# Transformer block stack with four attention types over 256 rows

A Trainium2 kernel in Tile, and a series of changes to it. Each change is traced through the code, then its result is given.

The kernel traces two Python generators, one per block of 128 rows, and steps them in turn with `t == 1` five steps behind `t == 0`. `Weights.get` loads each weight piece once for `t == 0`, splits it into `whi` and `wlo`, and keeps it in `made` until `t == 1` pops it, so a ring slot is held until the matmuls of both blocks have read it. The tensor engine accumulates three products per piece in PSUM, and the scalar and vector engines evacuate, normalise and split the results. Side generators such as `ffn_hidden` and `mla_heads` are advanced at their spawn and then once per step, so their work falls between the weight matmuls. Stage pools, `mlac` apart, and the extra weight slots `rawx` and `wringx` take turns in the same SBUF bytes; slots and data dependencies order the engines.

## The inputs

The reference program's inputs, by name, type and shape:

~~~text
x: float32 [1, 256, 1024]
norm1_w: float32 [1, 1024]
w_in: float32 [1, 1024, 6656]
q_norm_w: float32 [1, 64]
k_norm_w: float32 [1, 64]
w_ret_out: float32 [1, 1024, 1024]
w_moba_out: float32 [1, 512, 1024]
w_o: float32 [1, 1024, 1024]
norm2_w: float32 [1, 1024]
w_ffn_gate: float32 [1, 1024, 2816]
w_ffn_up: float32 [1, 1024, 2816]
w_ffn_down: float32 [1, 2816, 1024]
p_2: float32 [2, 1, 256, 256]
ffn1_w_in_2: float32 [2, 1024, 5632]
ffn1_w_out_2: float32 [2, 2816, 1024]
ffn2_w_in_2: float32 [2, 1024, 5632]
ffn2_w_out_2: float32 [2, 2816, 1024]
ln_g_2: float32 [2, 4, 1024]
ln_b_2: float32 [2, 4, 1024]
ple_w_gate_2: float32 [2, 1024, 1024]
ple_b_gate_2: float32 [2, 1024]
ple_w_proj_2: float32 [2, 256, 1024]
fox_w_in_2: float32 [1, 1024, 3088]
fox_b_f_2: float32 [1, 16]
fox_w_o_2: float32 [1, 1024, 1024]
mla_w_dq_2: float32 [1, 1024, 384]
mla_q_norm_2: float32 [1, 384]
mla_w_uq_2: float32 [1, 384, 16, 192]
mla_w_o_2: float32 [1, 2048, 1024]
kv_w_down_2: float32 [1024, 320]
kv_norm_2: float32 [256]
kv_w_up_2: float32 [256, 16, 256]
~~~

## The kernel

This version passes the check below.

~~~python
import math
from contextlib import ExitStack
import numpy as np
import concourse.bass as bass
import concourse.tile as tile
from concourse import bacc, mybir
from concourse._compat import with_exitstack
F32 = mybir.dt.float32
F32R = mybir.dt.float32r
BF16 = mybir.dt.bfloat16
AF = mybir.ActivationFunctionType
ALU = mybir.AluOpType
AX = mybir.AxisListType
PSUM = bass.MemoryType.PSUM
P = 128
D = 1024
S = 256
HID = 2816
NCH = HID // 256
ALPHA = (2 * 2) ** 0.25
NEG = -1e30
LAG = 5
RMS_LAG = 3
WARM = 0
W_BUFS = 8
RAW_BUFS = 3
W_EXTRA = 4
RAW_EXTRA = 2
class Weights:
    def __init__(self, nc, flat, raw, ring):
        self.nc, self.flat, self.raw, self.ring = nc, flat, raw, ring
        self.layout = {k: [] for k in flat}
        self.offset = {k: 0 for k in flat}
        self.made, self.count = {}, [0, 0]
        self.extra = None
    def get(self, t, key, kts, c0, n):
        i = self.count[t]
        self.count[t] += 1
        if t == 1:
            what, hi, lo = self.made.pop(i)
            assert what == (key, tuple(kts), c0, n)
            return hi, lo
        nc, w = self.nc, len(kts) * n
        assert w <= 1024
        off = self.offset[key]
        self.offset[key] = off + P * w
        self.layout[key].append((tuple(kts), c0, n))
        rawp, ring = self.raw, self.ring
        if self.extra is not None:
            rawp = self.extra[0] if i % (RAW_BUFS + RAW_EXTRA) < RAW_EXTRA else rawp
            ring = self.extra[1] if i % (W_BUFS + W_EXTRA) * W_EXTRA % (W_BUFS + W_EXTRA) < W_EXTRA else ring
        raw = rawp.tile([P, 1024], F32, tag="raw", name=f"raw{i}")
        hi = ring.tile([P, 1024], F32R, tag="whi", name=f"whi{i}")
        lo = ring.tile([P, 1024], F32R, tag="wlo", name=f"wlo{i}")
        nc.sync.dma_start(raw[:, :w], self.flat[key][off : off + P * w].rearrange("(p c) -> p c", p=P))
        nc.scalar.copy(hi[:, :w], raw[:, :w])
        for c in (slice(0, w // 2), slice(w // 2, w)):
            nc.vector.tensor_sub(lo[:, c], raw[:, c], hi[:, c].bitcast(F32))
        hi3 = hi[:, :w].rearrange("p (k n) -> p k n", k=len(kts))
        lo3 = lo[:, :w].rearrange("p (k n) -> p k n", k=len(kts))
        self.made[i] = ((key, tuple(kts), c0, n), hi3, lo3)
        return hi3, lo3
class Program:
    def __init__(self, ctx, tc, io, flat):
        self.tc, self.nc, self.io = tc, tc.nc, io
        pool = lambda name, bufs, **k: ctx.enter_context(tc.tile_pool(name=name, bufs=bufs, **k))
        self.const = pool("const", 1)
        self.resid = pool("resid", 1)
        self.xtp = pool("xtp", 4)
        self.tp = pool("tp", 6)
        self.gbp = pool("gbp", 3)
        self.work = pool("work", 5)
        self.small = pool("small", 8)
        self.mmp = pool("mmp", 2, space=PSUM)
        self.trp = pool("trp", 2, space=PSUM)
        self.accp = pool("accp", 2, space=PSUM)
        self.W = Weights(tc.nc, flat, pool("raw", RAW_BUFS), pool("wring", W_BUFS))
        self.bcache = {}
        self.sh = {}
        self.n = 0
        self.main = [self.run(0), self.run(1)]
        self.sides = [[], []]
        self.narrow = False
        self.after = None
        self.stage = self.extra = None
    def constants(self):
        nc, io = self.nc, self.io
        self.ident = self.const.tile([P, P], F32, name="ident")
        nc.sync.dma_start(self.ident, io["ident"])
        warm = self.work.tile([P, 1024], BF16, tag="w", name="warm")[:, :512]
        nc.vector.memset(warm, 0.0)
        bank = self.tr_bank()
        for _ in range(WARM):
            nc.tensor.matmul(bank, warm[:, :P], warm, start=True, stop=True)
        self.normw = self.const.tile([P, 2, 8], F32, name="normw")
        nc.sync.dma_start(self.normw, io["norm_w"])
        self.mhalf = self.const.tile([P, 8], F32, name="mhalf")
        nc.vector.memset(self.mhalf, -0.5)
    def mask_constants(self):
        nc, io = self.nc, self.io
        self.identb = self.const.tile([P, P], BF16, name="identb")
        nc.vector.tensor_copy(self.identb, self.ident)
        self.maskb = self.const.tile([P, 512], BF16, name="maskb")
        mf = self.wt("mf")
        nc.sync.dma_start(mf, io["mask"])
        nc.vector.tensor_copy(self.maskb, mf)
    def step(self, t):
        try:
            next(self.main[t])
        except StopIteration:
            return False
        for g in list(self.sides[t]):
            self.advance(t, g)
        return True
    def advance(self, t, g):
        try:
            next(g)
        except StopIteration:
            self.sides[t].remove(g)
    def spawn(self, t, g):
        self.sides[t].append(g)
        self.advance(t, g)
        return g
    def join(self, t, g):
        while g in self.sides[t]:
            yield
    def idle(self, n):
        for _ in range(n):
            yield
    def open_stage(self, **pools):
        if self.extra is not None:
            self.extra.close()
            self.extra = self.W.extra = None
        self.stage = self.stage or ExitStack()
        enter = lambda name, bufs: self.stage.enter_context(self.tc.tile_pool(name=name, bufs=bufs, side="right"))
        return [enter(name, bufs) for name, bufs in pools.items()]
    def close_stage(self):
        self.stage.close()
        self.stage = None
        self.open_extra()
    def open_extra(self):
        self.extra = ExitStack()
        enter = lambda name, bufs: self.extra.enter_context(self.tc.tile_pool(name=name, bufs=bufs))
        self.W.extra = [enter("rawx", RAW_EXTRA), enter("wringx", W_EXTRA)]
    def wt(self, name, pool=None, tag="w", w=512, **k):
        self.n += 1
        return (pool or self.work).tile([P, w], F32, tag=tag, name=f"{name}{self.n}", **k)
    def sm(self, name, shape):
        self.n += 1
        return self.small.tile([P] + list(shape), F32, tag="s%d" % int(np.prod(shape)), name=f"{name}{self.n}")
    def mm_bank(self):
        self.n += 1
        return self.mmp.tile([P, 512], F32, tag="mm", name=f"mm{self.n}")
    def tr_bank(self):
        self.n += 1
        return self.trp.tile([P, 512], F32, tag="tr", name=f"tr{self.n}")
    def acc_bank(self, t):
        self.n += 1
        return self.accp.tile([P, 512], F32, tag=f"acc{t}", name=f"acc{self.n}")
    def bcast(self, t, name, ap, w=D):
        if t == 0:
            g = self.gbp.tile([P, D], F32, tag="gb", name=f"gb_{name}")[:, :w]
            if self.after is not None:
                self.nc.gpsimd.tensor_copy(g[:, :1], self.after)
            self.nc.scalar.dma_start(g, ap.partition_broadcast(P))
            self.bcache[name] = g
            return g
        return self.bcache.pop(name)
    def rsqrt(self, v, n, scale, eps):
        u = self.sm("u", [n])
        self.nc.vector.tensor_scalar(u, v, scale, eps, op0=ALU.mult, op1=ALU.add)
        r = self.sm("rs", [n])
        self.nc.gpsimd.tensor_tensor(r, u, self.mhalf[:, :n], op=ALU.pow)
        return r
    def pair(self, t, nk, kind="T"):
        self.n += 1
        pool = self.xtp if kind == "X" else self.tp
        return tuple(
            pool.tile([P, 4, P], F32R, tag=f"{kind}{t}", name=f"{kind}{w}{t}_{self.n}")[:, :nk] for w in ("hi", "lo")
        )
    def split(self, dst, ps, nk):
        ps3 = ps[:, : nk * P].rearrange("p (k n) -> p k n", k=nk)
        hi, lo = dst
        self.nc.scalar.copy(hi, ps3)
        self.nc.vector.tensor_sub(lo, ps3, hi.bitcast(F32))
        return dst
    def to_tr(self, src, nk):
        tr = self.tr_bank()
        for k in range(nk):
            self.nc.tensor.transpose(tr[:, k * P : (k + 1) * P], src[:, k * P : (k + 1) * P], self.ident)
        return tr
    def transpose_split(self, t, src, nk, kind="T"):
        return self.split(self.pair(t, nk, kind), self.to_tr(src, nk), nk)
    def gemm(self, t, out, xT, xks, key, kts, c0, n, start, stop):
        whi, wlo = self.W.get(t, key, kts, c0, n)
        for j, k in enumerate(xks):
            xhi, xlo = xT[k // 4]
            a = xhi[:, k % 4, :]
            b = xlo[:, k % 4, :]
            s, e = start and j == 0, stop and j == len(xks) - 1
            self.nc.tensor.matmul(out, a, whi[:, j, :], start=s, stop=False)
            self.nc.tensor.matmul(out, a, wlo[:, j, :], start=False, stop=False)
            self.nc.tensor.matmul(out, b, whi[:, j, :], start=False, stop=e)
    def full(self, t, out, xT, nk, key, c0, n, step=2):
        for k0 in range(0, nk, step):
            ks = list(range(k0, min(nk, k0 + step)))
            self.gemm(t, out, xT, ks, key, ks, c0, n, k0 == 0, ks[-1] == nk - 1)
            yield
    def partial(self, t, accs, xT, nk, key, k0, first, last):
        for n in range(2):
            if accs[n] is None:
                accs[n] = self.acc_bank(t)
            for q in range(0, nk, 2):
                self.gemm(t, accs[n], xT, [q, q + 1], key, [k0 + q, k0 + q + 1], n * 512, 512,
                          first and q == 0, last and q == nk - 2)
                yield
    def rms(self, t, x):
        ss = self.sm("ss", [2])
        for n, c in enumerate(self.halves(x)):
            self.nc.scalar.activation(self.wt("sq"), c, AF.Square, accum_out=ss[:, n : n + 1])
        s1 = self.sm("s1", [1])
        self.nc.vector.tensor_add(s1, ss[:, 0:1], ss[:, 1:2])
        return self.rsqrt(s1, 1, 1.0 / D, 1e-6)
    def scaled_T(self, t, x, w):
        out = []
        for n, c in enumerate(self.halves(x)):
            tr = self.to_tr(c, 4)
            hi, lo = self.pair(t, 4, "X")
            for k in range(4):
                ps, wk = tr[:, k * P : (k + 1) * P], w[:, 4 * n + k : 4 * n + k + 1]
                self.nc.scalar.activation(hi[:, k, :], ps, AF.Copy, scale=wk)
                self.nc.vector.scalar_tensor_tensor(
                    lo[:, k, :], ps, wk, hi[:, k, :].bitcast(F32), op0=ALU.mult, op1=ALU.subtract
                )
            out.append((hi, lo))
        return out
    def x_T(self, t, halves):
        return [self.transpose_split(t, h, 4, "X") for h in halves]
    def halves(self, x):
        return [x[:, n * 512 : (n + 1) * 512] for n in range(2)]
    def layer_norm(self, t, x, i, j, accs=None, alpha=1.0, eps=1e-5, final=False, ss=None):
        nc = self.nc
        g = self.bcast(t, f"g{i}{j}", self.io["ln_g"][i, j])
        b = self.bcast(t, f"b{i}{j}", self.io["ln_b"][i, j])
        if accs is not None:
            ss = self.sm("ss", [2])
            for n, c in enumerate(self.halves(x)):
                nc.vector.scalar_tensor_tensor(
                    c, c, alpha, accs[n], op0=ALU.mult, op1=ALU.add, accum_out=ss[:, n : n + 1]
                )
        nm = self.sm("nm", [1])
        nc.vector.tensor_scalar(nm, ss[:, 0:1], ss[:, 1:2], -1.0 / D, op0=ALU.add, op1=ALU.mult)
        vs = self.sm("vs", [2])
        for n, c in enumerate(self.halves(x)):
            nc.scalar.activation(self.wt("sq"), c, AF.Square, bias=nm, accum_out=vs[:, n : n + 1])
        yield
        v = self.sm("v", [1])
        nc.vector.tensor_add(v, vs[:, 0:1], vs[:, 1:2])
        rs = self.rsqrt(v, 1, 1.0 / D, eps)
        for n in range(2):
            c = slice(n * 512, (n + 1) * 512)
            nc.vector.scalar_tensor_tensor(x[:, c], x[:, c], nm, g[:, c], op0=ALU.add, op1=ALU.mult)
            if n == 0:
                yield
            nc.vector.scalar_tensor_tensor(x[:, c], x[:, c], rs, b[:, c], op0=ALU.mult, op1=ALU.add)
            if final:
                nc.scalar.dma_start(self.io["out"][t * P : (t + 1) * P, c], x[:, c])
            yield
    def row_rms(self, c, w, g):
        nc = self.nc
        sq = self.wt("sq")
        ss = self.sm("ss", [1])
        nc.scalar.activation(sq[:, :w], c[:, :w], AF.Square, accum_out=ss)
        rs = self.rsqrt(ss, 1, 1.0 / w, 1e-6)
        n = self.wt("n")
        nc.vector.scalar_tensor_tensor(n[:, :w], c[:, :w], rs, g, op0=ALU.mult, op1=ALU.mult)
        return n
    def ffn_hidden(self, t, ps, rs, out):
        nc = self.nc
        s = self.wt("sl")[:, :256]
        h = self.wt("hs", tag="hs", w=256, bufs=2)
        if rs is None:
            nc.scalar.activation(s, ps[:, 0:256], AF.Silu)
            nc.vector.tensor_mul(h, ps[:, 256:512], s)
        else:
            nc.scalar.activation(s, ps[:, 0:256], AF.Silu, scale=rs)
            nc.vector.scalar_tensor_tensor(h, ps[:, 256:512], rs, s, op0=ALU.mult, op1=ALU.mult)
        yield
        out.append(self.transpose_split(t, h, 2))
    def ffn(self, t, xT, gu, down, rs=None):
        accs = [None, None]
        prev = None
        for c in range(NCH + 1):
            if c < NCH:
                ps = self.mm_bank()
                yield from self.full(t, ps, xT, 8, gu, c * 512, 512)
                hT = []
                new = (self.spawn(t, self.ffn_hidden(t, ps, rs, hT)), hT)
            if prev is not None:
                yield from self.join(t, prev[0])
                yield from self.partial(t, accs, prev[1], 2, down, 2 * (c - 1), c == 1, c == NCH)
            prev = new
        return accs
    def softmax_T(self, t, banks, scores, pT):
        nc, sp = self.nc, self.sp
        nk = P * (t + 1)
        pt = {}
        for heads in banks:
            hb = len(heads)
            w = hb * nk
            ps = self.tr_bank()
            ps3 = ps[:, :w].rearrange("p (h k) -> p h k", h=hb)
            for j, h in enumerate(heads):
                scores(h, ps[:, j * nk : (j + 1) * nk], j == 0)
            nc.tensor.matmul(
                ps3[:, :, t * P :], self.identb, self.maskb[:, : hb * P].rearrange("p (h k) -> p h k", h=hb),
                start=False, stop=True,
            )
            nm = self.sm("nm", [hb])
            nc.vector.tensor_reduce(nm, ps3, axis=AX.X, op=ALU.max, negate=True)
            pr = self.wt("pr", sp, f"pr{t}", 256 if self.narrow and t == 0 else 512)
            pr3 = pr[:, :w].rearrange("p (h k) -> p h k", h=hb)
            su = self.sm("su", [hb])
            for j in range(hb):
                nc.scalar.activation(pr3[:, j, :], ps3[:, j, :], AF.Exp, bias=nm[:, j : j + 1], accum_out=su[:, j : j + 1])
            rc = self.sm("rc", [hb])
            nc.vector.reciprocal(rc, su)
            nc.vector.tensor_mul(pr3, pr3, rc.unsqueeze(2).to_broadcast([P, hb, nk]))
            for j, h in enumerate(heads):
                pt[h] = pr3[:, j, :]
            yield
        for kb in range(t + 1):
            tr = self.tr_bank()
            for h in range(4):
                nc.tensor.transpose(tr[:, h * P : (h + 1) * P], pt[h][:, kb * P : (kb + 1) * P], self.ident)
            s = self.wt("pT", sp, "pT", bufs=3)
            nc.scalar.copy(s, tr)
            pT.append(s.rearrange("p (h q) -> p h q", h=4))
            yield
    def pv64(self, t, pT, vs, v0):
        po = self.tr_bank()
        for h in range(4):
            r0 = 64 * (h % 2)
            o = po[r0 : r0 + 64, (h // 2) * P : (h // 2 + 1) * P]
            for kb in range(t + 1):
                self.nc.tensor.matmul(
                    o, vs[kb][:, v0 + h * 64 : v0 + (h + 1) * 64], pT[kb][:, h, :], start=kb == 0, stop=kb == t
                )
        return po
    def first_block(self, t, x):
        nc, io, sh = self.nc, self.io, self.sh
        hT = self.scaled_T(t, x, self.normw[:, 0, :])
        rs = self.rms(t, x)
        if t == 0:
            self.sp, sc = self.open_stage(b1=2, b1c=1)
        sp = self.sp
        ps = self.mm_bank()
        yield from self.full(t, ps, hT, 8, "w_in", 0, 512)
        if t == 0:
            self.mask_constants()
            self.qkw = sc.tile([P, 2], F32, name="qkw")
            nc.sync.dma_start(self.qkw, io["qk_norm"])
            nc.vector.tensor_scalar_mul(self.qkw[:, 0:1], self.qkw[:, 0:1], 0.125)
            self.rot = []
            for u in range(2):
                r = sc.tile([P, 2, P], F32, name=f"rot{u}")
                nc.sync.dma_start(r, io["rot_ret"][u])
                self.rot.append(r)
            self.dm = sc.tile([P, 4, 2, P], F32, name="dm")
            nc.sync.dma_start(self.dm, io["decay"])
        mv = self.wt(f"mv{t}", sp, f"mv{t}", bufs=1)
        nc.scalar.activation(mv, ps, AF.Copy, scale=rs)
        sh["mv", t] = mv
        mobaT = self.pair(t, 4)
        sides = []
        for g in range(2):
            ps = self.mm_bank()
            yield from self.full(t, ps, hT, 8, "w_in", 512 + g * 512, 512)
            sides.append(self.spawn(t, self.moba_heads(t, g, ps, rs, mobaT)))
        accs = [None, None]
        late = None
        for g in range(2):
            base = 1536 + g * 1536
            ps = self.mm_bank()
            yield from self.full(t, ps, hT, 8, "w_in", base, 512)
            rv = self.wt("rv", sp, "rv", bufs=3)
            nc.scalar.activation(rv, ps, AF.Copy, scale=rs)
            sh["rv", t, g] = rv
            ps = self.mm_bank()
            yield from self.full(t, ps, hT, 8, "w_in", base + 512, 512)
            o = self.wt("ro", sp, "ro", bufs=2)
            ret = self.spawn(t, self.ret_heads(t, g, ps, rs, o))
            if late is not None:
                yield from self.join(t, late[0])
                yield from self.partial(t, accs, late[1], 4, "w_ret", 0, True, False)
            ps = self.mm_bank()
            yield from self.full(t, ps, hT, 8, "w_in", base + 1024, 512)
            retT = []
            late = (self.spawn(t, self.ret_gate(t, ps, rs, o, ret, retT)), retT)
        mT, mixes = [], []
        for n in range(2):
            ps = self.mm_bank()
            yield from self.full(t, ps, hT, 8, "w_in", 4608 + n * 1024, 512)
            sg = self.wt("sga", sp, f"pr{t}")
            nc.scalar.activation(sg, ps, AF.Sigmoid, scale=rs)
            ps = self.mm_bank()
            yield from self.full(t, ps, hT, 8, "w_in", 5120 + n * 1024, 512)
            sb = self.wt("sgb", sp, f"pr{t}")
            nc.scalar.activation(sb, ps, AF.Sigmoid, scale=rs)
            if n == 0:
                yield from self.join(t, late[0])
                yield from self.partial(t, accs, late[1], 4, "w_ret", 4, False, True)
                for g in sides:
                    yield from self.join(t, g)
            nc.vector.tensor_mul(sg, accs[n], sg)
            ps = self.mm_bank()
            yield from self.full(t, ps, [mobaT], 4, "w_moba", n * 512, 512)
            mixes.append(self.spawn(t, self.mix(t, ps, sg, sb, mT)))
        accs = [None, None]
        for kk in range(2):
            yield from self.join(t, mixes[kk])
            yield from self.partial(t, accs, [mT[kk]], 4, "w_o", 4 * kk, kk == 0, kk == 1)
        for n in range(2):
            c = slice(n * 512, (n + 1) * 512)
            nc.vector.tensor_add(x[:, c], x[:, c], accs[n])
        rs = self.rms(t, x)
        if t == 0:
            self.after = self.const.tile([P, 1], F32, name="after")
            nc.gpsimd.tensor_copy(self.after, rs)
        yield from self.idle(RMS_LAG)
        hT = self.scaled_T(t, x, self.normw[:, 1, :])
        if t == 1:
            self.close_stage()
        accs = yield from self.ffn(t, hT, "ffn_gu", "ffn_down", rs)
        for n in range(2):
            c = slice(n * 512, (n + 1) * 512)
            nc.vector.tensor_add(x[:, c], x[:, c], accs[n])
        yield from self.idle(3)
        return self.x_T(t, self.halves(x))
    def mix(self, t, ps, sg, sb, mT):
        nc = self.nc
        nc.vector.tensor_mul(sb, ps, sb)
        nc.vector.tensor_add(sg, sg, sb)
        yield
        mT.append(self.transpose_split(t, sg, 4))
    def moba_heads(self, t, g, ps, rs, mobaT):
        nc, sh, sp = self.nc, self.sh, self.sp
        qk = self.wt("qk", sp, "qk")
        nc.scalar.activation(qk, ps, AF.Copy, scale=rs)
        qk3 = qk.rearrange("p (h d) -> p h d", h=8)
        sq = self.wt("sq")
        nc.scalar.activation(sq, qk, AF.Square)
        ss = self.sm("ss", [8])
        nc.vector.tensor_reduce(ss, sq.rearrange("p (h d) -> p h d", h=8), axis=AX.X, op=ALU.add)
        rs = self.rsqrt(ss, 8, 1.0 / 64, 1e-6)
        nc.vector.tensor_mul(qk3, qk3, rs.unsqueeze(2).to_broadcast([P, 8, 64]))
        yield
        tr3 = self.to_tr(qk, 4).rearrange("p (k n) -> p k n", k=4)
        qT = sp.tile([P, 2, P], F32, tag="qT", bufs=3, name=f"mqT{t}{g}")
        if t == 0:
            sh["mk", g] = sp.tile([P, 2, S], F32, tag="kT", bufs=3, name=f"mkT{g}")
        kT = sh["mk", g]
        nc.scalar.activation(qT, tr3[:, 0:2, :], AF.Copy, scale=self.qkw[:, 0:1])
        nc.scalar.activation(kT[:, :, t * P : (t + 1) * P], tr3[:, 2:4, :], AF.Copy, scale=self.qkw[:, 1:2])
        yield
        def scores(h, out, first):
            r = slice(64 * (h % 2), 64 * (h % 2) + 64)
            nc.tensor.matmul(out, qT[r, h // 2, :], kT[r, h // 2, : P * (t + 1)], start=first, stop=False)
        pT = []
        yield from self.softmax_T(t, ((0, 2), (1, 3)), scores, pT)
        po = self.pv64(t, pT, [sh["mv", u] for u in range(t + 1)], g * 256)
        self.split([m[:, 2 * g : 2 * g + 2, :] for m in mobaT], po, 2)
    def rotate(self, dst, src, table, half, nv):
        nc = self.nc
        w = 2 * half
        s4 = src.rearrange("p (v s h) -> p v s h", v=nv, s=2)
        tmp = self.wt("rt")[:, : nv * w]
        t4 = tmp.rearrange("p (v s h) -> p v s h", v=nv, s=2)
        nc.vector.tensor_mul(
            dst.rearrange("p (v w) -> p v w", v=nv),
            src.rearrange("p (v w) -> p v w", v=nv),
            table[:, 0, :].unsqueeze(1).to_broadcast([P, nv, w]),
        )
        for s in range(2):
            nc.vector.tensor_mul(
                t4[:, :, s, :],
                s4[:, :, 1 - s, :],
                table[:, 1, s * half : (s + 1) * half].unsqueeze(1).to_broadcast([P, nv, half]),
            )
        nc.vector.tensor_add(dst, dst, tmp)
    def ret_heads(self, t, g, ps, rs, o):
        nc, sh, sp = self.nc, self.sh, self.sp
        qk = self.wt("rqk", sp, "qk")
        raw = self.wt("rqr")
        nc.scalar.activation(raw, ps, AF.Copy, scale=rs)
        self.rotate(qk, raw, self.rot[t], 64, 4)
        yield
        tr3 = self.to_tr(qk, 4).rearrange("p (k n) -> p k n", k=4)
        qT = sp.tile([P, 2, P], F32, tag="qT", bufs=3, name=f"rqT{t}{g}")
        if t == 0:
            sh["rk", g] = sp.tile([P, 2, S], F32, tag="kT", bufs=3, name=f"rkT{g}")
        kT = sh["rk", g]
        nc.scalar.copy(qT, tr3[:, 0:2, :])
        nc.scalar.copy(kT[:, :, t * P : (t + 1) * P], tr3[:, 2:4, :])
        yield
        pss = self.tr_bank()
        w = 256 * (t + 1)
        ps4 = pss[:, :w].rearrange("p (h b n) -> p h b n", h=2, b=t + 1)
        for h in range(2):
            for b in range(t + 1):
                nc.tensor.matmul(ps4[:, h, b, :], kT[:, h, b * P : (b + 1) * P], qT[:, h, :], start=True, stop=True)
        s = self.wt("rs", sp, "pT", bufs=3)
        s4 = s[:, :w].rearrange("p (h b n) -> p h b n", h=2, b=t + 1)
        dm = self.dm[:, 2 * g : 2 * g + 2, 1 - t :, :]
        if t == 0:
            nc.vector.tensor_mul(s4[:, :, 0, :], ps4[:, :, 0, :], dm[:, :, 0, :])
        else:
            nc.vector.tensor_mul(s, pss, dm.rearrange("p h b n -> p (h b n)"))
        yield
        po = self.tr_bank()
        for h in range(2):
            for b in range(t + 1):
                nc.tensor.matmul(
                    po[:, h * 256 : (h + 1) * 256],
                    s4[:, h, b, :],
                    sh["rv", b, g][:, h * 256 : (h + 1) * 256],
                    start=b == 0,
                    stop=b == t,
                )
        st = self.sm("st", [2, 6])
        mv = self.sm("mv", [2, 2])
        for h in range(2):
            nc.vector.bn_stats(st[:, h, :], po[:, h * 256 : (h + 1) * 256])
            nc.vector.bn_aggr(mv[:, h, :], st[:, h, :])
        rs = self.rsqrt(mv[:, :, 1], 2, 1.0, 1e-5)
        for h in range(2):
            c = slice(h * 256, (h + 1) * 256)
            nc.vector.tensor_scalar(
                o[:, c], po[:, c], mv[:, h, 0:1], rs[:, h : h + 1], op0=ALU.subtract, op1=ALU.mult
            )
    def ret_gate(self, t, ps, rs, o, ret, retT):
        nc = self.nc
        sg = self.wt("rg")
        nc.scalar.activation(sg, ps, AF.Silu, scale=rs)
        assert ret not in self.sides[t]
        nc.vector.tensor_mul(o, o, sg)
        yield
        retT.append(self.transpose_split(t, o, 4))
    def fox(self, t, x, xT):
        nc, io, sh = self.nc, self.io, self.sh
        if t == 0:
            self.sp, sc = self.open_stage(fox=2, foxc=1)
            self.bf = sc.tile([P, 16], F32, name="bf")
            nc.scalar.dma_start(self.bf, io["fox_b"].partition_broadcast(P))
            self.tri = sc.tile([P, 2, P], F32, name="tri")
            nc.scalar.dma_start(self.tri, io["tri"])
            self.logf = [sc.tile([P, 16], F32, name=f"logf{u}") for u in range(2)]
            self.cum = [sc.tile([P, 16], F32, name=f"cum{u}") for u in range(2)]
        sp = self.sp
        ps = self.mm_bank()
        self.gemm(t, ps[:, :16], xT, list(range(8)), "fox_f", list(range(8)), 0, 16, True, True)
        yield
        self.spawn(t, self.fox_forget(t, ps))
        vt = self.wt(f"fv{t}", sp, f"fv{t}", D, bufs=1)
        sh["fv", t] = vt
        for n in range(2):
            ps = self.mm_bank()
            yield from self.full(t, ps, xT, 8, "fox_in", n * 512, 512)
            nc.scalar.copy(vt[:, n * 512 : (n + 1) * 512], ps)
        heads = []
        for g in range(4):
            ps = self.mm_bank()
            yield from self.full(t, ps, xT, 8, "fox_in", 1024 + g * 512, 512)
            oT = []
            heads.append((self.spawn(t, self.fox_heads(t, g, ps, oT)), oT))
        accs = [None, None]
        for g in range(4):
            yield from self.join(t, heads[g][0])
            yield from self.partial(t, accs, heads[g][1], 2, "fox_o", 2 * g, g == 0, g == 3)
        if t == 1:
            self.close_stage()
        self.spawn(t, self.layer_norm(t, x, 0, 1, accs, ALPHA))
        yield from self.idle(LAG)
        return self.x_T(t, self.halves(x))
    def fox_forget(self, t, ps):
        nc = self.nc
        z, a, e, u, l = (self.sm(k, [16]) for k in "zaeul")
        nc.vector.tensor_add(z, ps[:, :16], self.bf)
        nc.vector.scalar_tensor_tensor(a, z, -1.0, z, op0=ALU.mult, op1=ALU.max)
        nc.scalar.activation(e, a, AF.Exp, scale=-1.0)
        nc.vector.tensor_scalar_add(u, e, 1.0)
        nc.scalar.activation(l, u, AF.Ln)
        c, r = self.sm("c", [16]), self.sm("r", [16])
        nc.vector.tensor_scalar_sub(c, u, 1.0)
        nc.vector.tensor_sub(c, e, c)
        nc.vector.reciprocal(r, u)
        nc.vector.tensor_mul(c, c, r)
        nc.vector.tensor_add(l, l, c)
        nc.vector.scalar_tensor_tensor(self.logf[t], z, 0.0, l, op0=ALU.min, op1=ALU.subtract)
        yield
        yield
        yield
        pc = self.tr_bank()
        for b in range(t + 1):
            nc.tensor.matmul(pc[:, :16], self.tri[:, 0 if b == t else 1, :], self.logf[b], start=b == 0, stop=b == t)
        nc.vector.tensor_copy(self.cum[t], pc[:, :16])
    def fox_heads(self, t, g, ps, oT):
        nc, sh, sp = self.nc, self.sh, self.sp
        ps3 = ps.rearrange("p (h d) -> p h d", h=8)
        qk = sp.tile([P, 8, 66], F32, tag="fqk", name=f"fqk{t}{g}")
        nc.scalar.mul(qk[:, 0:4, 0:64], ps3[:, 0:4, :], 0.125)
        nc.vector.tensor_copy(qk[:, 4:8, 0:64], ps3[:, 4:8, :])
        cg = self.cum[t][:, 4 * g : 4 * g + 4]
        nc.gpsimd.memset(qk[:, 0:4, 64], 1.0)
        nc.gpsimd.memset(qk[:, 4:8, 65], 1.0)
        nc.gpsimd.tensor_copy(qk[:, 0:4, 65], cg)
        nc.vector.tensor_scalar_mul(qk[:, 4:8, 64], cg, -1.0)
        yield
        qT = sp.tile([66, 4, P], F32, tag="fqT", name=f"fqT{t}{g}")
        if t == 0:
            sh["fk", g] = sp.tile([66, 4, S], F32, tag="fkT", bufs=3, name=f"fkT{g}")
        kT = sh["fk", g]
        for s, dst in ((0, qT), (1, kT[:, :, t * P : (t + 1) * P])):
            tr = self.tr_bank()
            for h in range(4):
                nc.tensor.transpose(tr[:66, h * P : (h + 1) * P], qk[:, 4 * s + h, :], self.ident)
            nc.scalar.copy(dst, tr[:66, :].rearrange("p (h n) -> p h n", h=4))
        yield
        def scores(h, out, first):
            nc.tensor.matmul(out, qT[:, h, :], kT[:, h, : P * (t + 1)], start=first, stop=False)
        pT = []
        yield from self.softmax_T(t, ((0, 1, 2, 3),) if t == 0 else ((0, 1), (2, 3)), scores, pT)
        po = self.pv64(t, pT, [sh["fv", b] for b in range(t + 1)], g * 256)
        oT.append(self.split(self.pair(t, 2), po, 2))
    def kv_down(self, t, xT):
        nc, io = self.nc, self.io
        if t == 0:
            (sc,) = self.open_stage(mlac=1)
            self.open_extra()
            self.mrot = []
            for u in range(2):
                r = sc.tile([P, 2, 64], F32, name=f"mrot{u}")
                nc.scalar.dma_start(r, io["rot_mla"][u])
                self.mrot.append(r)
            self.kvn = sc.tile([P, 256], F32, name="kvn")
            nc.scalar.dma_start(self.kvn, io["kv_norm"].partition_broadcast(P))
            self.krT = sc.tile([P, S], F32, name="krT")
            self.cT = [
                tuple(sc.tile([P, 2, P], F32R, tag=f"cT{w}{u}", name=f"cT{w}{u}") for w in ("hi", "lo"))
                for u in range(2)
            ]
        ps = self.mm_bank()
        yield from self.full(t, ps[:, :320], xT, 8, "kv_down", 0, 320, step=3)
        self.spawn(t, self.kv_latent(t, ps))
    def kv_latent(self, t, ps):
        nc, sp = self.nc, self.sp
        c = self.wt("ckv")
        nc.scalar.copy(c[:, :320], ps[:, :320])
        n = self.row_rms(c, 256, self.kvn)
        kr = self.wt("kr")
        self.rotate(kr[:, 0:64], c[:, 256:320], self.mrot[t], 32, 1)
        nc.vector.tensor_copy(kr[:, 64:128], kr[:, 0:64])
        yield
        yield
        self.split(self.cT[t], self.to_tr(n, 2), 2)
        nc.scalar.copy(self.krT[:, t * P : (t + 1) * P], self.to_tr(kr, 1)[:, :P])
    def kv_up(self, t, g):
        nc, sh, sp = self.nc, self.sh, self.sp
        ps = self.mm_bank()
        yield from self.full(t, ps, [self.cT[t]], 2, "kv_up", g * 1024, 512)
        self.spawn(t, self.keys_T(t, g, ps))
        ps = self.mm_bank()
        yield from self.full(t, ps, [self.cT[t]], 2, "kv_up", g * 1024 + 512, 512)
        v = self.wt("mlav", sp, "mlav", bufs=6)
        nc.scalar.copy(v, ps)
        sh["mlav", t, g] = v
    def keys_T(self, t, g, ps):
        nc, sh, sp = self.nc, self.sh, self.sp
        kn = self.wt("kn")
        nc.scalar.copy(kn, ps)
        yield
        if t == 0:
            sh["kn", g] = sp.tile([P, 4, S], F32, tag="knT", bufs=3, name=f"knT{g}")
        tr = self.to_tr(kn, 4)
        nc.scalar.copy(sh["kn", g][:, :, t * P : (t + 1) * P], tr.rearrange("p (k n) -> p k n", k=4))
    def mla(self, t, x, xT):
        nc = self.nc
        if t == 0:
            self.narrow = True
            (self.sp,) = self.open_stage(mla=2)
        for g in range(2):
            yield from self.kv_up(t, g)
        xT = yield from xT(LAG - 4)
        ps = self.mm_bank()
        yield from self.full(t, ps[:, :384], xT, 8, "mla_dq", 0, 384)
        c = self.wt("cq")
        nc.scalar.copy(c[:, :384], ps[:, :384])
        n = self.row_rms(c, 384, self.bcast(t, "qn", self.io["mla_q_norm"], 384))
        yield from self.idle(3)
        cqT = [self.transpose_split(t, n, 3, "X")]
        heads = []
        def queries(g):
            ps = self.mm_bank()
            yield from self.full(t, ps, cqT, 3, "mla_uq", g * 768, 512)
            pr = self.mm_bank()
            yield from self.full(t, pr[:, :256], cqT, 3, "mla_uq", g * 768 + 512, 256, step=3)
            oT = []
            heads.append((self.spawn(t, self.mla_heads(t, g, ps, pr, oT)), oT))
        accs = [None, None]
        def out(g):
            yield from self.join(t, heads[g][0])
            yield from self.partial(t, accs, heads[g][1], 4, "mla_o", 4 * g, g == 0, g == 3)
        yield from queries(0)
        yield from self.kv_up(t, 2)
        yield from queries(1)
        yield from out(0)
        yield from queries(2)
        yield from self.kv_up(t, 3)
        yield from queries(3)
        for g in range(1, 4):
            yield from out(g)
        if t == 1:
            self.close_stage()
        self.spawn(t, self.layer_norm(t, x, 1, 1, accs, ALPHA))
        yield from self.idle(LAG)
        return self.x_T(t, self.halves(x))
    def mla_heads(self, t, g, ps, pr, oT):
        nc, sh, sp = self.nc, self.sh, self.sp
        scale = 192.0**-0.5
        nk = P * (t + 1)
        qn = self.wt("qn", sp, "qn")
        nc.scalar.mul(qn, ps, scale)
        qs = self.wt("qs")[:, :256]
        nc.scalar.mul(qs, pr[:, :256], scale)
        qr = self.wt("qr", sp, "qr", 256)
        self.rotate(qr, qs, self.mrot[t], 32, 4)
        yield
        qnT = sp.tile([P, 4, P], F32, tag="qnT", name=f"qnT{t}{g}")
        nc.scalar.copy(qnT, self.to_tr(qn, 4).rearrange("p (k n) -> p k n", k=4))
        qrT = sp.tile([P, 2, P], F32, tag="qrT", name=f"qrT{t}{g}")
        nc.scalar.copy(qrT, self.to_tr(qr, 2)[:, :256].rearrange("p (k n) -> p k n", k=2))
        knT = sh["kn", g]
        yield
        def scores(h, out, first):
            r = slice(64 * (h % 2), 64 * (h % 2) + 64)
            nc.tensor.matmul(out, qnT[:, h, :], knT[:, h, :nk], start=first, stop=False)
            nc.tensor.matmul(out, qrT[r, h // 2, :], self.krT[r, :nk], start=False, stop=False)
        pT = []
        yield from self.softmax_T(t, ((0, 2), (1, 3)), scores, pT)
        po = self.tr_bank()
        for h in range(4):
            for b in range(t + 1):
                nc.tensor.matmul(
                    po[:, h * P : (h + 1) * P],
                    sh["mlav", b, g][:, h * P : (h + 1) * P],
                    pT[b][:, h, :],
                    start=b == 0,
                    stop=b == t,
                )
        oT.append(self.split(self.pair(t, 4), po, 4))
    def ple(self, t, x, i, final):
        nc, io = self.nc, self.io
        pr = self.wt("p", tag="hs", w=256, bufs=2)
        nc.scalar.dma_start(pr, io["p"][i, t * P : (t + 1) * P, :])
        pT = [self.transpose_split(t, pr, 2)]
        bias = self.bcast(t, f"ple{i}", io["ple_b"][i])
        accs = [None, None]
        yield from self.partial(t, accs, pT, 2, f"ple_p{i}", 0, True, True)
        yield from self.idle(LAG - 2)
        xT = self.x_T(t, self.halves(x))
        ss = self.sm("ss", [2])
        for n in range(2):
            c = slice(n * 512, (n + 1) * 512)
            ps = self.mm_bank()
            yield from self.full(t, ps, xT, 8, f"ple_g{i}", n * 512, 512)
            g = self.wt("pg")
            nc.vector.tensor_add(g, ps, bias[:, c])
            nc.scalar.activation(g, g, AF.Sigmoid)
            nc.vector.tensor_mul(g, accs[n], g)
            nc.vector.scalar_tensor_tensor(
                x[:, c], x[:, c], ALPHA, g, op0=ALU.mult, op1=ALU.add, accum_out=ss[:, n : n + 1]
            )
        ln = self.spawn(t, self.layer_norm(t, x, i, 3, final=final, ss=ss))
        yield from self.idle(LAG)
        yield from self.join(t, ln)
        if not final:
            return self.x_T(t, self.halves(x))
    def run(self, t):
        nc = self.nc
        x = self.resid.tile([P, D], F32, name=f"x{t}")
        for c in (slice(0, 512), slice(512, 1024)):
            nc.sync.dma_start(x[:, c], self.io["x"][t * P : (t + 1) * P, c])
        if t == 0:
            self.constants()
        xT = yield from self.first_block(t, x)
        for i in range(2):
            if i == 1:
                yield from self.kv_down(t, xT)
            accs = yield from self.ffn(t, xT, f"f1_gu{i}", f"f1_d{i}")
            self.spawn(t, self.layer_norm(t, x, i, 0, accs, 2 * ALPHA, 4e-5))
            self.after = None
            def normed(n):
                yield from self.idle(n)
                return self.x_T(t, self.halves(x))
            if i == 0:
                xT = yield from normed(LAG)
                xT = yield from self.fox(t, x, xT)
            else:
                xT = yield from self.mla(t, x, normed)
            accs = yield from self.ffn(t, xT, f"f2_gu{i}", f"f2_d{i}")
            self.spawn(t, self.layer_norm(t, x, i, 2, accs, 2 * ALPHA, 4e-5))
            xT = yield from self.ple(t, x, i, i == 1)
@with_exitstack
def tile_blocks(ctx: ExitStack, tc: tile.TileContext, io, flat):
    prog = Program(ctx, tc, io, flat)
    alive = [True, True]
    step = 0
    while any(alive):
        for t in range(2):
            if alive[t] and step >= t * LAG:
                alive[t] = prog.step(t)
        step += 1
    prog.extra.close()
    return prog.W.layout
def _constants():
    c = {"ident": np.eye(P, dtype=np.float32)}
    tri = np.where(np.arange(P)[None, :] <= np.arange(P)[:, None], 0.0, NEG).astype(np.float32)
    c["mask"] = np.tile(tri, (1, 4))
    le = (np.arange(P)[:, None] <= np.arange(P)[None, :]).astype(np.float32)
    c["tri"] = np.stack([le, np.ones((P, P), np.float32)], 1)
    h = np.arange(4, dtype=np.float32)
    lg = np.log1p(-np.exp2(-5.0 - h)).astype(np.float32).astype(np.float64)
    m, n = np.arange(P)[:, None], np.arange(P)[None, :]
    dec = np.zeros((P, 4, 2, P))
    for i in range(4):
        dec[:, i, 0] = np.exp((n + P - m) * lg[i])
        dec[:, i, 1] = np.where(n >= m, np.exp(np.maximum(n - m, 0) * lg[i]), 0.0)
    c["decay"] = (dec * P**-0.5).astype(np.float32)
    def rot(half):
        inv = (np.float32(10000.0) ** (-np.arange(half, dtype=np.float32) / np.float32(half))).astype(np.float32)
        ang = (np.arange(S, dtype=np.float32)[:, None] * inv[None, :]).astype(np.float32).astype(np.float64)
        cos, sin = np.cos(ang), np.sin(ang)
        tab = np.stack([np.concatenate([cos, cos], 1), np.concatenate([-sin, sin], 1)], 1)
        return tab.reshape(2, P, 2, 2 * half).astype(np.float32)
    c["rot_ret"], c["rot_mla"] = rot(64), rot(32)
    return c
def _cols(w, *spans):
    return np.concatenate([w[:, a:b] for a, b in spans], axis=1)
def kernel(
    x, norm1_w, w_in, q_norm_w, k_norm_w, w_ret_out, w_moba_out, w_o, norm2_w, w_ffn_gate,
    w_ffn_up, w_ffn_down, p_2, ffn1_w_in_2, ffn1_w_out_2, ffn2_w_in_2, ffn2_w_out_2, ln_g_2,
    ln_b_2, ple_w_gate_2, ple_b_gate_2, ple_w_proj_2, fox_w_in_2, fox_b_f_2, fox_w_o_2,
    mla_w_dq_2, mla_q_norm_2, mla_w_uq_2, mla_w_o_2, kv_w_down_2, kv_norm_2, kv_w_up_2,
):
    from concourse.bass_utils import run_bass_kernel_spmd as _run
    A = np.asarray
    wi = A(w_in)[0]
    rq, rk, rv, rg, mq, mk, mv, ga, gb = np.cumsum([0, 512, 512, 1024, 1024, 512, 512, 512, 1024])
    spans = [(mv, mv + 512)]
    for g in range(2):
        spans += [(mq + 256 * g, mq + 256 * g + 256), (mk + 256 * g, mk + 256 * g + 256)]
    for g in range(2):
        spans += [(rv + 512 * g, rv + 512 * g + 512), (rq + 256 * g, rq + 256 * g + 256),
                  (rk + 256 * g, rk + 256 * g + 256), (rg + 512 * g, rg + 512 * g + 512)]
    for g in range(2):
        spans += [(ga + 512 * g, ga + 512 * g + 512), (gb + 512 * g, gb + 512 * g + 512)]
    def gate_up(gate, up):
        parts = []
        for c in range(NCH):
            parts += [gate[:, 256 * c : 256 * c + 256], up[:, 256 * c : 256 * c + 256]]
        return np.concatenate(parts, axis=1)
    fi = A(fox_w_in_2)[0]
    fspans = [(2048, 3072)]
    for g in range(4):
        fspans += [(256 * g, 256 * g + 256), (1024 + 256 * g, 1280 + 256 * g)]
    up = A(kv_w_up_2)
    uq = A(mla_w_uq_2)[0]
    upc, uqc = [], []
    for g in range(4):
        hs = slice(4 * g, 4 * g + 4)
        upc += [up[:, hs, :128].reshape(256, 512), up[:, hs, 128:].reshape(256, 512)]
        uqc += [uq[:, hs, :128].reshape(384, 512), uq[:, hs, 128:].reshape(384, 256)]
    mats = {
        "w_in": _cols(wi, *spans), "w_ret": A(w_ret_out)[0], "w_moba": A(w_moba_out)[0], "w_o": A(w_o)[0],
        "ffn_gu": gate_up(A(w_ffn_gate)[0], A(w_ffn_up)[0]), "ffn_down": A(w_ffn_down)[0],
        "fox_f": fi[:, 3072:], "fox_in": _cols(fi, *fspans), "fox_o": A(fox_w_o_2)[0],
        "kv_down": A(kv_w_down_2), "kv_up": np.concatenate(upc, axis=1),
        "mla_dq": A(mla_w_dq_2)[0], "mla_uq": np.concatenate(uqc, axis=1), "mla_o": A(mla_w_o_2)[0],
    }
    for i in range(2):
        for f, win, wout in (("f1", ffn1_w_in_2, ffn1_w_out_2), ("f2", ffn2_w_in_2, ffn2_w_out_2)):
            w = A(win)[i]
            mats[f"{f}_gu{i}"] = gate_up(w[:, :HID], w[:, HID:])
            mats[f"{f}_d{i}"] = A(wout)[i]
        mats[f"ple_g{i}"] = A(ple_w_gate_2)[i]
        mats[f"ple_p{i}"] = A(ple_w_proj_2)[i]
    qk = np.stack([np.tile(A(q_norm_w)[0], 2), np.tile(A(k_norm_w)[0], 2)], axis=1)
    norms = np.stack([A(w)[0].reshape(8, P).T for w in (norm1_w, norm2_w)], axis=1)
    host = {
        "x": A(x)[0], "norm_w": norms, "qk_norm": qk, "p": A(p_2)[:, 0],
        "ln_g": A(ln_g_2), "ln_b": A(ln_b_2), "ple_b": A(ple_b_gate_2), "fox_b": A(fox_b_f_2)[0],
        "mla_q_norm": A(mla_q_norm_2)[0], "kv_norm": A(kv_norm_2),
    }
    host.update(_constants())
    nc = bacc.Bacc("TRN2", target_bir_lowering=False, num_devices=1)
    io = {
        k: nc.dram_tensor(f"in_{k}", list(v.shape), mybir.dt.from_np(v.dtype), kind="ExternalInput").ap()
        for k, v in host.items()
    }
    flat = {
        k: nc.dram_tensor(f"w_{k}", [v.size], mybir.dt.from_np(v.dtype), kind="ExternalInput").ap()
        for k, v in mats.items()
    }
    io["out"] = nc.dram_tensor("out", [S, D], F32, kind="ExternalOutput").ap()
    with tile.TileContext(nc) as tc:
        layout = tile_blocks(tc, io, flat)
    feed = {f"in_{k}": np.ascontiguousarray(v) for k, v in host.items()}
    for k, w in mats.items():
        parts = []
        for kts, c0, n in layout[k]:
            rows = w[kts[0] * P : (kts[-1] + 1) * P, c0 : c0 + n].reshape(len(kts), P, n)
            parts.append(rows.transpose(1, 0, 2).reshape(-1))
        feed[f"w_{k}"] = np.concatenate(parts)
        assert feed[f"w_{k}"].size == w.size
    r = _run(nc, [feed], core_ids=[0])
    return r.results[0]["out"].reshape(1, S, D)
~~~

## The check

Each version is built for the chip and then run in the instruction-level simulator with its race detector on. The run must end, and the outputs must be finite and agree with the reference within bounds. A version can fail by a data race (a PSUM bank conflict among them), a semaphore race, a deadlock, NaN or inf, wrong values, a read of memory that it has not written, or a refusal by the build. The simulator fills memory that was never written with NaN and refuses most reads of bytes that still belong to an earlier tile. Tile gives a tile its slot at its first write; tiles of one tag take their slots in the order in which the code first writes them, while other ready work may be reordered; a deadlock over slots is found when the kernel is built.

## Change 1, to the kernel above

~~~diff
--- before.py
+++ after.py
@@ -20,7 +20,9 @@
 ALPHA = (2 * 2) ** 0.25
 NEG = -1e30
 LAG = 5
+LAG_EXTRA = 5
 RMS_LAG = 3
+RAMP = 4
 WARM = 0
 W_BUFS = 8
 RAW_BUFS = 3
@@ -112,6 +114,8 @@
         for g in list(self.sides[t]):
             self.advance(t, g)
         return True
+    def lag(self):
+        return LAG if self.W.extra is None else LAG_EXTRA
     def advance(self, t, g):
         try:
             next(g)
@@ -287,10 +291,12 @@
             nc.vector.scalar_tensor_tensor(h, ps[:, 256:512], rs, s, op0=ALU.mult, op1=ALU.mult)
         yield
         out.append(self.transpose_split(t, h, 2))
-    def ffn(self, t, xT, gu, down, rs=None):
+    def ffn(self, t, xT, gu, down, rs=None, last_extra=None):
         accs = [None, None]
         prev = None
         for c in range(NCH + 1):
+            if t == 0 and c == last_extra:
+                self.W.extra = None
             if c < NCH:
                 ps = self.mm_bank()
                 yield from self.full(t, ps, xT, 8, gu, c * 512, 512)
@@ -580,7 +586,7 @@
         if t == 1:
             self.close_stage()
         self.spawn(t, self.layer_norm(t, x, 0, 1, accs, ALPHA))
-        yield from self.idle(LAG)
+        yield from self.idle(self.lag())
         return self.x_T(t, self.halves(x))
     def fox_forget(self, t, ps):
         nc = self.nc
@@ -690,7 +696,7 @@
             (self.sp,) = self.open_stage(mla=2)
         for g in range(2):
             yield from self.kv_up(t, g)
-        xT = yield from xT(LAG - 4)
+        xT = yield from xT(1)
         ps = self.mm_bank()
         yield from self.full(t, ps[:, :384], xT, 8, "mla_dq", 0, 384)
         c = self.wt("cq")
@@ -722,7 +728,7 @@
         if t == 1:
             self.close_stage()
         self.spawn(t, self.layer_norm(t, x, 1, 1, accs, ALPHA))
-        yield from self.idle(LAG)
+        yield from self.idle(self.lag())
         return self.x_T(t, self.halves(x))
     def mla_heads(self, t, g, ps, pr, oT):
         nc, sh, sp = self.nc, self.sh, self.sp
@@ -766,7 +772,7 @@
         bias = self.bcast(t, f"ple{i}", io["ple_b"][i])
         accs = [None, None]
         yield from self.partial(t, accs, pT, 2, f"ple_p{i}", 0, True, True)
-        yield from self.idle(LAG - 2)
+        yield from self.idle(self.lag() - 2)
         xT = self.x_T(t, self.halves(x))
         ss = self.sm("ss", [2])
         for n in range(2):
@@ -781,7 +787,7 @@
                 x[:, c], x[:, c], ALPHA, g, op0=ALU.mult, op1=ALU.add, accum_out=ss[:, n : n + 1]
             )
         ln = self.spawn(t, self.layer_norm(t, x, i, 3, final=final, ss=ss))
-        yield from self.idle(LAG)
+        yield from self.idle(self.lag())
         yield from self.join(t, ln)
         if not final:
             return self.x_T(t, self.halves(x))
@@ -796,14 +802,14 @@
         for i in range(2):
             if i == 1:
                 yield from self.kv_down(t, xT)
-            accs = yield from self.ffn(t, xT, f"f1_gu{i}", f"f1_d{i}")
+            accs = yield from self.ffn(t, xT, f"f1_gu{i}", f"f1_d{i}", last_extra=NCH - 2 if i == 1 else None)
             self.spawn(t, self.layer_norm(t, x, i, 0, accs, 2 * ALPHA, 4e-5))
             self.after = None
             def normed(n):
                 yield from self.idle(n)
                 return self.x_T(t, self.halves(x))
             if i == 0:
-                xT = yield from normed(LAG)
+                xT = yield from normed(self.lag())
                 xT = yield from self.fox(t, x, xT)
             else:
                 xT = yield from self.mla(t, x, normed)
@@ -813,13 +819,16 @@
 @with_exitstack
 def tile_blocks(ctx: ExitStack, tc: tile.TileContext, io, flat):
     prog = Program(ctx, tc, io, flat)
-    alive = [True, True]
-    step = 0
-    while any(alive):
-        for t in range(2):
-            if alive[t] and step >= t * LAG:
-                alive[t] = prog.step(t)
-        step += 1
+    alive = True
+    behind = 0
+    while alive:
+        alive = prog.step(0)
+        behind += 1
+        while behind > prog.lag():
+            prog.step(1)
+            behind -= 1
+    while prog.step(1):
+        pass
     prog.extra.close()
     return prog.W.layout
 def _constants():
~~~

The change adds `lag()`, uses it for several idle counts and for a rewritten stepping loop in `tile_blocks`, and clears `W.extra` near the end of one `ffn`. Two things are to be checked: whether the new loop lets `t == 1` pop each `made` entry only after `t == 0` has put it there, and whether the base `whi`/`wlo` slots suffice once `W.extra` is `None`.

With `LAG = 5` and `LAG_EXTRA = 5`, `lag()` returns 5 on both branches. In the main loop `prog.step(1)` runs only while `behind` exceeds 5, so `t == 1` starts after the sixth step of `t == 0` and stays five steps back. Both blocks make the same gets in the same order, at most one per step, with equal idle counts; a `join` can cost `t == 1` more steps than `t == 0`, never fewer, since its `softmax_T` yields more often. Each `made` entry is stored before its pop, and the final `while prog.step(1)` follows every get of `t == 0`.

`c == last_extra` holds at c = 9 of the `f1_gu1` pass, from get 368. When `t == 0` traces get p, `t == 1` has traced p - 6, so six tiles are live per tag. In `mla` the join in `out(0)` costs `t == 1` one step, because its head needs seven advances against six; then seven are live. `wring` has eight slots, so the piece at p - 8 already has its last reader earlier in the code. No first write in `wring` waits on a reader behind it.

Verdict: it passes the check.

Result: the version passed the check.

## Change 2, on top of change 1

~~~diff
--- before.py
+++ after.py
@@ -20,9 +20,8 @@
 ALPHA = (2 * 2) ** 0.25
 NEG = -1e30
 LAG = 5
-LAG_EXTRA = 5
+LAG_EXTRA = 8
 RMS_LAG = 3
-RAMP = 4
 WARM = 0
 W_BUFS = 8
 RAW_BUFS = 3
~~~

The change raises `LAG_EXTRA` from 5 to 8, so that `lag()` is longer while `W.extra` is set, and drops the unused `RAMP`. Two things are to be checked: whether `whi` and `wlo` have slots for every get that `t == 1` has yet to consume, and whether no stage tile of `fox` waits on a `wringx` tile whose last reader is queued behind it.

While the `mla` stage is open `W.extra` is `None`, so `t == 0` ends `mla` with an idle of 5. `t == 1` calls `close_stage()` first, which runs `open_extra()`, and then idles 8. The join in `out(0)` has also cost `t == 1` one step, seven advances against six. With the loop's lag back at 8, `t == 1` stands 8 + 3 + 1 = 12 steps behind: 13 live gets for 8 + 4 slots.

The `f2_gu1` pass starts at get 422 with four gets at c = 0 and six at c = 1 to 10, so every chunk from c = 1 begins on a multiple of three, in `wringx`. The first get of c = 1 and the next three multiples fill its four slots, and the first get of c = 3 needs a fifth. `t == 1` traces c = 1 just after `t == 0` traces c = 3, so its `mm` bank must be first written after that of c = 3. That bank waits for the c = 3 weight, the weight for the c = 1 slot, and the slot for the later bank: a circle.

At `fox`, `t == 0` has idled 8 and `t == 1` has traced every earlier get, so the stage tiles wait on nothing behind them.

Verdict: it deadlocks.

Result: the version deadlocked.

~~~text
DeadlockException: Deadlock detected!
Tile gb_g13_13794 (needed by I-13795, InstDMACopy from kernel.py::168) is waiting for a slot of tag 'gb' of pool 'gbp' (bufs=3); all of that tag's slots are held by gb_b12_13460, gb_g12_13458, gb_ple1_13481.
Tile whi438_12304 (needed by I-12307, InstTensorCopy from kernel.py::57) is waiting for a slot of tag 'whi' of pool 'wringx' (bufs=4); all of that tag's slots are held by whi426_12069, whi429_12118, whi432_12171, whi435_12235.
Tile whi442_12396 (needed by I-12399, InstTensorCopy from kernel.py::57) is waiting for a slot of tag 'whi' of pool 'wring' (bufs=8); all of that tag's slots are held by whi427_12089, whi428_12103, whi433_12184, whi434_12197, whi436_12258, whi437_12284, whi439_12335, whi440_12354.
[cut]
~~~

## Change 3, on top of change 1

~~~diff
--- before.py
+++ after.py
@@ -20,9 +20,8 @@
 ALPHA = (2 * 2) ** 0.25
 NEG = -1e30
 LAG = 5
-LAG_EXTRA = 5
+LAG_EXTRA = 7
 RMS_LAG = 3
-RAMP = 4
 WARM = 0
 W_BUFS = 8
 RAW_BUFS = 3
@@ -115,7 +114,7 @@
             self.advance(t, g)
         return True
     def lag(self):
-        return LAG if self.W.extra is None else LAG_EXTRA
+        return LAG if self.extra is None else LAG_EXTRA
     def advance(self, t, g):
         try:
             next(g)
@@ -802,7 +801,7 @@
         for i in range(2):
             if i == 1:
                 yield from self.kv_down(t, xT)
-            accs = yield from self.ffn(t, xT, f"f1_gu{i}", f"f1_d{i}", last_extra=NCH - 2 if i == 1 else None)
+            accs = yield from self.ffn(t, xT, f"f1_gu{i}", f"f1_d{i}")
             self.spawn(t, self.layer_norm(t, x, i, 0, accs, 2 * ALPHA, 4e-5))
             self.after = None
             def normed(n):
~~~

The change sets `LAG_EXTRA` to 7, makes `lag()` test `self.extra`, and stops passing `last_extra`, so `W.extra` stays set until `open_stage` clears it. Two things are to be checked: whether `mla` tiles can take the bytes of `wringx` without waiting on work queued behind them, and whether the `whi`/`wlo` slots suffice where `t == 0` and `t == 1` read different values from `lag()`.

`mla` opens its pool in the step of get 382, when `t == 1` has traced up to 374; of the unread gets, 375, 378 and 381 lie in `wringx`. The lag falls from 7 to 5, so `t == 1` traces 375 to 377 at once, and 378 one round later together with `ffn_hidden` of c = 10. By then `t == 0` has put two `sq` of its `layer_norm` and the g = 0 `kn` ahead of `sl` in tag `w`, and one `keys_T` bank ahead in `tr`, which has two. The `sq` come from `x`, and that `kn` copies a bank that needs no tile of the `mla` pool. So `sl`, the transpose and the matmuls of 380 and 381 go ahead while `knT` and `mlav` wait, and the bytes come free.

Around `fox` the idles are 7 and 5, then 5 and 7, which cancel. After `mla` they are 5 and 7, and `out(0)` adds one: ten steps back, eleven live gets. Eleven consecutive gets hold at most four multiples of three and eight others, the sizes of `wringx` and `wring`. Get 423 precedes `open_extra()` and sits in `wring`; 422 to 425, 427, 428, 430 and 431 fill eight, and `t == 1` traces 422 just before 433.

Verdict: it passes the check.

Result: the version passed the check.

## Change 4, on top of change 3

~~~diff
--- before.py
+++ after.py
@@ -294,8 +294,6 @@
         accs = [None, None]
         prev = None
         for c in range(NCH + 1):
-            if t == 0 and c == last_extra:
-                self.W.extra = None
             if c < NCH:
                 ps = self.mm_bank()
                 yield from self.full(t, ps, xT, 8, gu, c * 512, 512)
@@ -808,7 +806,7 @@
                 yield from self.idle(n)
                 return self.x_T(t, self.halves(x))
             if i == 0:
-                xT = yield from normed(self.lag())
+                xT = yield from normed(LAG)
                 xT = yield from self.fox(t, x, xT)
             else:
                 xT = yield from self.mla(t, x, normed)
~~~

The change removes the `last_extra` test inside `ffn` and makes the wait before `fox` a fixed `LAG` steps instead of `lag()`. Two things are to be checked: whether the first gets of `fox` find free `whi` and `wlo` slots in the base ring, and whether the `fox` stage tiles can take the bytes of `rawx` and `wringx` without waiting on `t == 1` work queued behind them.

When `t == 0` enters `fox` after 5 idles at lag 7, `t == 1` has traced up to get 201. Only 202 and 203 are pending, in `wring`; with `fox_f` that is three of eight slots. Get 201 was the last multiple of three, so no `wringx` tile awaits a reader, and raw tiles are read only inside `get`. Both places hold.

Now both blocks idle 5 before `fox`, but after it `t == 0` idles 5 and `t == 1`, past `close_stage()`, idles 7. It enters the next passes nine steps back. When `mla` opens, 373 to 381 are unread, 381 in `wringx`. `t == 1` takes three steps, and 374 opens its c = 10 `mm` bank. The g = 0 value bank of `t == 0` takes the other `mm` slot and waits for `mlav`, whose bytes still belong to 381.

The g = 1 key bank finds no slot. Its copy `kn` precedes, in tag `w`, the `sl` that `t == 1` spawns with get 378. So `sl` waits for `kn`, `kn` for a bank, the c = 10 bank for `sl`, and the value bank for 381, whose matmul needs the `hT` made from `sl`. Unread weights then fill `wring`.

Verdict: it deadlocks.

Result: the version deadlocked.

~~~text
DeadlockException: Deadlock detected!
Tile gb_g11_11875 (needed by I-11876, InstDMACopy from kernel.py::168) is waiting for a slot of tag 'gb' of pool 'gbp' (bufs=3); all of that tag's slots are held by gb_b10_10284, gb_g10_10282, gb_qn_10568.
Tile mm1006_10373 (needed by I-10381, InstMatmult from kernel.py::204) is waiting for a slot of tag 'mm' of pool 'mmp' (bufs=2); all of that tag's slots are held by mm1001_10328, mm1003_10343.
Tile whi389_10538 (needed by I-10541, InstTensorCopy from kernel.py::57) is waiting for a slot of tag 'whi' of pool 'wring' (bufs=8); all of that tag's slots are held by whi380_10234, whi382_10303, whi383_10345, whi384_10375, whi385_10399, whi386_10463, whi387_10482, whi388_10501.
[cut]
~~~

## Change 5, on top of change 3

~~~diff
--- before.py
+++ after.py
@@ -20,8 +20,9 @@
 ALPHA = (2 * 2) ** 0.25
 NEG = -1e30
 LAG = 5
-LAG_EXTRA = 7
+LAG_EXTRA = 5
 RMS_LAG = 3
+RAMP = 4
 WARM = 0
 W_BUFS = 8
 RAW_BUFS = 3
@@ -290,12 +291,10 @@
             nc.vector.scalar_tensor_tensor(h, ps[:, 256:512], rs, s, op0=ALU.mult, op1=ALU.mult)
         yield
         out.append(self.transpose_split(t, h, 2))
-    def ffn(self, t, xT, gu, down, rs=None, last_extra=None):
+    def ffn(self, t, xT, gu, down, rs=None):
         accs = [None, None]
         prev = None
         for c in range(NCH + 1):
-            if t == 0 and c == last_extra:
-                self.W.extra = None
             if c < NCH:
                 ps = self.mm_bank()
                 yield from self.full(t, ps, xT, 8, gu, c * 512, 512)
@@ -808,7 +807,7 @@
                 yield from self.idle(n)
                 return self.x_T(t, self.halves(x))
             if i == 0:
-                xT = yield from normed(self.lag())
+                xT = yield from normed(LAG)
                 xT = yield from self.fox(t, x, xT)
             else:
                 xT = yield from self.mla(t, x, normed)
~~~

The change sets `LAG_EXTRA` back to 5, adds an unused `RAMP`, removes `last_extra` from `ffn`, and makes the wait before `fox` a fixed `LAG`. Two things are to be checked: whether `lag()` keeps `t == 1` the same number of steps behind throughout, and whether the `wringx` tiles still pending when `open_stage` closes their pool are released without waiting on the stage tiles that follow.

Both branches of `lag()` give 5, so from the fifth round on each round ends with `behind` at 5, and both blocks idle equally wherever `lag()` is read. Only the join in `out(0)` differs: the head of `t == 1` needs seven advances against six and costs it one step. Live gets are six before that and seven after, within the eight slots of `wring`.

At `fox` and at `kv_down`, `t == 0` has just idled 5, so `t == 1` has traced every get and nothing is pending in `wringx`. At `mla`, get 382, `t == 1` has traced 376; 378 and 381 are pending there. It traces 377 in that round and 378 in the next, where it also spawns `ffn_hidden` of c = 10. Ahead of its `sl` in tag `w` stand two `sq` of `layer_norm`, which come from `x`, and the g = 0 `kn`, which reads a bank that needs no tile of the `mla` pool; ahead of its transpose stands one `keys_T` bank of two in `tr`. The g = 1 `kn` is traced two rounds later. So `hT` is made, 380 and 381 accumulate into `acc1` banks already open, and the bytes pass to `knT` and `mlav`.

Verdict: it passes the check.

Result: the version passed the check.

## Change 6, on top of change 1

~~~diff
--- before.py
+++ after.py
@@ -115,7 +115,7 @@
             self.advance(t, g)
         return True
     def lag(self):
-        return LAG if self.W.extra is None else LAG_EXTRA
+        return min(1 + self.W.count[0] // RAMP, LAG if self.W.extra is None else LAG_EXTRA)
     def advance(self, t, g):
         try:
             next(g)
@@ -461,6 +461,7 @@
         rs = self.rsqrt(ss, 8, 1.0 / 64, 1e-6)
         nc.vector.tensor_mul(qk3, qk3, rs.unsqueeze(2).to_broadcast([P, 8, 64]))
         yield
+        yield
         tr3 = self.to_tr(qk, 4).rearrange("p (k n) -> p k n", k=4)
         qT = sp.tile([P, 2, P], F32, tag="qT", bufs=3, name=f"mqT{t}{g}")
         if t == 0:
@@ -772,7 +773,7 @@
         bias = self.bcast(t, f"ple{i}", io["ple_b"][i])
         accs = [None, None]
         yield from self.partial(t, accs, pT, 2, f"ple_p{i}", 0, True, True)
-        yield from self.idle(self.lag() - 2)
+        yield from self.idle(LAG - 2)
         xT = self.x_T(t, self.halves(x))
         ss = self.sm("ss", [2])
         for n in range(2):
@@ -787,7 +788,7 @@
                 x[:, c], x[:, c], ALPHA, g, op0=ALU.mult, op1=ALU.add, accum_out=ss[:, n : n + 1]
             )
         ln = self.spawn(t, self.layer_norm(t, x, i, 3, final=final, ss=ss))
-        yield from self.idle(self.lag())
+        yield from self.idle(LAG)
         yield from self.join(t, ln)
         if not final:
             return self.x_T(t, self.halves(x))
~~~

The change makes `lag()` ramp up from 1 with `W.count[0]`, adds a second `yield` in `moba_heads`, and fixes two waits in `ple` at `LAG`. Two things are to be checked: whether `t == 0` creates every shared `sh` and `made` entry before `t == 1` uses it at the short lags, and whether `qk`, `qT`, `pT` and `tr` slots come free in the new interleaving.

`W.count[0]` is 1 after the first step, so `lag()` is 1 and `t == 1` first runs after the second step of `t == 0`. The lag gains one every four gets and stays at 5 from count 16. It is never below 1, and `prog.step(0)` advances its side generators before `prog.step(1)` runs. What `t == 0` makes at its step n, such as `made[i]`, `self.sp`, `self.qkw` or `sh["mk", g]`, exists at least one round before `t == 1` reaches its own step n.

With the second `yield`, `qk` lives from its spawn to the end of the next step, and spawns of one block that use it are at least four steps apart: one per block, two slots. `qT` lives from the third to the fifth advance: one per block, three slots. The two `pr` tiles of a head group, in a tag of their own block, are last read by the seventh advance, five steps after the spawn; the g = 1 group writes its first at its fourth advance, six steps after the g = 0 spawn. `pT` needs one tile for `t == 0` and two for `t == 1`, three slots; the retention scores in that tag come after their own block's moba reads. Each `tr` bank is written and read within one advance, so none is held over a `yield`. By the first `normed`, `W.count[0]` is 204 and `lag()` equals the `LAG` in `ple`.

Verdict: it passes the check.

Result: the version passed the check.

## Change 7, to the kernel above

~~~diff
--- before.py
+++ after.py
@@ -20,7 +20,9 @@
 ALPHA = (2 * 2) ** 0.25
 NEG = -1e30
 LAG = 5
+LAG_EXTRA = 5
 RMS_LAG = 3
+RAMP = 4
 WARM = 0
 W_BUFS = 8
 RAW_BUFS = 3
@@ -112,6 +114,8 @@
         for g in list(self.sides[t]):
             self.advance(t, g)
         return True
+    def lag(self):
+        return min(1 + self.W.count[0] // RAMP, LAG if self.W.extra is None else LAG_EXTRA)
     def advance(self, t, g):
         try:
             next(g)
@@ -287,10 +291,12 @@
             nc.vector.scalar_tensor_tensor(h, ps[:, 256:512], rs, s, op0=ALU.mult, op1=ALU.mult)
         yield
         out.append(self.transpose_split(t, h, 2))
-    def ffn(self, t, xT, gu, down, rs=None):
+    def ffn(self, t, xT, gu, down, rs=None, last_extra=None):
         accs = [None, None]
         prev = None
         for c in range(NCH + 1):
+            if t == 0 and c == last_extra:
+                self.W.extra = None
             if c < NCH:
                 ps = self.mm_bank()
                 yield from self.full(t, ps, xT, 8, gu, c * 512, 512)
@@ -722,7 +728,7 @@
         if t == 1:
             self.close_stage()
         self.spawn(t, self.layer_norm(t, x, 1, 1, accs, ALPHA))
-        yield from self.idle(LAG)
+        yield from self.idle(self.lag())
         return self.x_T(t, self.halves(x))
     def mla_heads(self, t, g, ps, pr, oT):
         nc, sh, sp = self.nc, self.sh, self.sp
@@ -796,7 +802,7 @@
         for i in range(2):
             if i == 1:
                 yield from self.kv_down(t, xT)
-            accs = yield from self.ffn(t, xT, f"f1_gu{i}", f"f1_d{i}")
+            accs = yield from self.ffn(t, xT, f"f1_gu{i}", f"f1_d{i}", last_extra=NCH - 2 if i == 1 else None)
             self.spawn(t, self.layer_norm(t, x, i, 0, accs, 2 * ALPHA, 4e-5))
             self.after = None
             def normed(n):
~~~

The change adds a ramped `lag()` used for one wait in `mla`, and clears `W.extra` near the end of one `ffn`, leaving the loop in `tile_blocks` as it was. Two things are to be checked: whether the base `raw`, `whi` and `wlo` slots suffice after `W.extra` is cleared, and whether `lag()` gives both row blocks enough steps for `layer_norm` to be traced before `x_T`.

A `raw` tile is read by `nc.scalar.copy` and two `tensor_sub`, all traced inside the same `get` of `t == 0`, so its three slots wait on `t == 1` only through the `whi` and `wlo` slots. `W.extra` is cleared at c = 9 of the `f1_gu1` pass, from get 368. When `t == 0` traces get p, `t == 1` has traced p - 6, so six `whi` and six `wlo` are live. In `mla` the join in `out(0)` costs `t == 1` one step, seven advances against six, and seven are live. `wring` has eight slots, so the piece at p - 8 has been read earlier in the code. The last `wringx` get before `mla` is 366, and `t == 1` has traced 376 when `mla` opens its pool.

`lag()` is read at the end of `mla`, where `W.count[0]` is at least 422, so the minimum is 5 for both blocks. `layer_norm` advances once at its spawn in step A and again when A ends; its fourth advance, at the end of A + 2, traces the last write of `x`. `idle` covers A to A + 4 and `x_T` comes in A + 5, after both halves are written.

Verdict: it passes the check.

Result: the version passed the check.
